# Mix stage: attention-output transpose moved to the M bank, RMS sum of squares deferred a step, probability transposes and exponentials reordered

A Trainium2 kernel in raw Bass, reviewed for correctness before it was run.

## The reference

~~~python
import jax
import jax.numpy as jnp
from jax import lax
import numpy as np
D_MODEL = 1024
BATCH = 1
SEQ = 1024
DEPTH = 1
DEC_BATCH = 1
DEC_SEQ = 64
PAST_LEN = 128
CHUNK = 64
EPS = 1e-6
A_HEADS = 8
A_HEAD_DIM = 64
A_WIDTH = A_HEADS * A_HEAD_DIM
BAND_CHUNKS = 8
BAND_PAST = BAND_CHUNKS * CHUNK
BAND_LEN = BAND_PAST + CHUNK
REL_CLIP = 128
MASK_VALUE = -1e30
R_HEADS = 4
R_KEY_DIM = 128
R_VAL_DIM = 128
R_QK_WIDTH = R_HEADS * R_KEY_DIM
R_V_WIDTH = R_HEADS * R_VAL_DIM
ROPE_BASE = 10000.0
P_HEADS = 8
P_KEYS = 128
P_EXPERTS = P_KEYS * P_KEYS
P_QUERY_DIM = 256
P_HALF = P_QUERY_DIM // 2
P_TOPK = 16
P_TOKEN_BLOCK = 128
IN_SIZES = (A_WIDTH, A_WIDTH, A_WIDTH, R_QK_WIDTH, R_QK_WIDTH, R_V_WIDTH, R_V_WIDTH, D_MODEL, D_MODEL)
IN_WIDTH = sum(IN_SIZES)
kernel_name = "streaming_band_attn_retention_peer"
def rms_norm(x, g):
    xf = x.astype(jnp.float32)
    y = xf * lax.rsqrt(jnp.mean(xf * xf, axis=-1, keepdims=True) + EPS)
    return (y * g.astype(jnp.float32)).astype(x.dtype)
def rotary(x, pos):
    half = x.shape[-1] // 2
    inv = ROPE_BASE ** (-jnp.arange(half, dtype=jnp.float32) / half)
    ang = pos.astype(jnp.float32)[:, None] * inv[None, :]
    cos = jnp.cos(ang)[None, :, None, :]
    sin = jnp.sin(ang)[None, :, None, :]
    xf = x.astype(jnp.float32)
    x1, x2 = xf[..., :half], xf[..., half:]
    return jnp.concatenate([x1 * cos - x2 * sin, x1 * sin + x2 * cos], axis=-1).astype(x.dtype)
def mixer_inputs(h, pos, w_in, q_norm_g, k_norm_g):
    B, T, _ = h.shape
    z = h @ w_in
    offs = [int(o) for o in np.cumsum(IN_SIZES)[:-1]]
    qa, ka, va, qr, kr, vr, gr, gate_a, gate_r = jnp.split(z, offs, axis=-1)
    qa = rms_norm(qa.reshape(B, T, A_HEADS, A_HEAD_DIM), q_norm_g)
    ka = rms_norm(ka.reshape(B, T, A_HEADS, A_HEAD_DIM), k_norm_g)
    va = va.reshape(B, T, A_HEADS, A_HEAD_DIM)
    qr = rotary(qr.reshape(B, T, R_HEADS, R_KEY_DIM), pos)
    kr = rotary(kr.reshape(B, T, R_HEADS, R_KEY_DIM), pos) * (R_KEY_DIM ** -0.5)
    vr = vr.reshape(B, T, R_HEADS, R_VAL_DIM)
    return qa, ka, va, qr, kr, vr, gr, gate_a, gate_r
def band_attention(q, k, v, qpos, kpos, kvalid, rel_bias):
    s = jnp.einsum('bqhd,bkhd->bhqk', q, k).astype(jnp.float32) * (A_HEAD_DIM ** -0.5)
    rel = jnp.clip(qpos[:, None] - kpos[None, :], -REL_CLIP, REL_CLIP) + REL_CLIP
    s = s + rel_bias.astype(jnp.float32)[:, rel]
    s = jnp.where(kvalid[None, None, None, :], s, MASK_VALUE)
    p = jax.nn.softmax(s, axis=-1).astype(v.dtype)
    return jnp.einsum('bhqk,bkhd->bqhd', p, v)
def attention_prompt(q, k, v, rel_bias):
    B, S, H, Dh = q.shape
    nc = S // CHUNK
    kp = jnp.pad(k, ((0, 0), (BAND_PAST, 0), (0, 0), (0, 0)))
    vp = jnp.pad(v, ((0, 0), (BAND_PAST, 0), (0, 0), (0, 0)))
    qc = q.reshape(B, nc, CHUNK, H, Dh).swapaxes(0, 1)
    local_q = jnp.arange(CHUNK)
    local_k = jnp.arange(BAND_LEN) - BAND_PAST
    def one_chunk(args):
        c, qb = args
        start = c * CHUNK
        kb = lax.dynamic_slice_in_dim(kp, start, BAND_LEN, axis=1)
        vb = lax.dynamic_slice_in_dim(vp, start, BAND_LEN, axis=1)
        kvalid = (start + local_k) >= 0
        return band_attention(qb, kb, vb, local_q, local_k, kvalid, rel_bias)
    out = lax.map(one_chunk, (jnp.arange(nc), qc))
    return out.swapaxes(0, 1).reshape(B, S, H, Dh)
def retention_block(q, k, v, state):
    L = q.shape[1]
    dt = q.dtype
    log_gamma = jnp.log1p(-(2.0 ** (-5.0 - jnp.arange(R_HEADS, dtype=jnp.float32))))
    idx = jnp.arange(L, dtype=jnp.float32)
    diff = idx[:, None] - idx[None, :]
    decay = jnp.where(diff >= 0, jnp.exp(log_gamma[:, None, None] * jnp.maximum(diff, 0.0)), 0.0)
    inner = jnp.einsum('blhd,bmhd->bhlm', q, k) * decay.astype(dt)[None]
    o = jnp.einsum('bhlm,bmhe->blhe', inner, v)
    q_decay = jnp.exp(log_gamma[None, :] * (idx[:, None] + 1.0)).astype(dt)
    o = o + jnp.einsum('blhd,bhde->blhe', q, state) * q_decay[None, :, :, None]
    k_decay = jnp.exp(log_gamma[None, :] * (L - 1.0 - idx)[:, None]).astype(dt)
    state_decay = jnp.exp(log_gamma * L).astype(dt)
    new_state = state * state_decay[None, :, None, None] + jnp.einsum('blhd,lh,blhe->bhde', k, k_decay, v)
    return o, new_state
def retention_prompt(q, k, v):
    B, S, H, dk = q.shape
    nc = S // CHUNK
    def to_chunks(a):
        return a.reshape(B, nc, CHUNK, H, a.shape[-1]).swapaxes(0, 1)
    s0 = jnp.zeros((B, H, dk, v.shape[-1]), q.dtype)
    def step(s, qkv):
        o, s_new = retention_block(qkv[0], qkv[1], qkv[2], s)
        return s_new, o
    s_fin, o = lax.scan(step, s0, (to_chunks(q), to_chunks(k), to_chunks(v)))
    return o.swapaxes(0, 1).reshape(B, S, H, v.shape[-1]), s_fin
def peer(h, w_query, sub_keys, expert_u, expert_v):
    n = h.shape[0]
    nb = -(-n // P_TOKEN_BLOCK)
    hp = jnp.pad(h, ((0, nb * P_TOKEN_BLOCK - n), (0, 0))).reshape(nb, P_TOKEN_BLOCK, D_MODEL)
    def one_block(hb):
        t = hb.shape[0]
        qry = (hb @ w_query).reshape(t, P_HEADS, 2, P_HALF)
        s = jnp.einsum('thcd,hckd->thck', qry, sub_keys).astype(jnp.float32)
        top_s, top_i = lax.top_k(s, P_TOPK)
        cand_s = (top_s[:, :, 0, :, None] + top_s[:, :, 1, None, :]).reshape(t, P_HEADS, P_TOPK * P_TOPK)
        cand_i = (top_i[:, :, 0, :, None] * P_KEYS + top_i[:, :, 1, None, :]).reshape(t, P_HEADS, P_TOPK * P_TOPK)
        best_s, best_pos = lax.top_k(cand_s, P_TOPK)
        expert = jnp.take_along_axis(cand_i, best_pos, axis=-1)
        gate = jax.nn.softmax(best_s, axis=-1)
        a = jnp.einsum('td,thkd->thk', hb, expert_u[expert]).astype(jnp.float32)
        act = (jax.nn.gelu(a, approximate=False) * gate).astype(hb.dtype)
        return jnp.einsum('thk,thkd->td', act, expert_v[expert])
    out = lax.map(one_block, hp)
    return out.reshape(nb * P_TOKEN_BLOCK, D_MODEL)[:n]
def layer_forward(x, pos, attend, retain, p):
    (mix_g, w_in, q_g, k_g, rel_b, r_g, w_ba, w_br, w_o, ffn_g, w_q, s_keys, e_u, e_v) = p
    B, T, _ = x.shape
    h = rms_norm(x, mix_g)
    qa, ka, va, qr, kr, vr, gr, gate_a, gate_r = mixer_inputs(h, pos, w_in, q_g, k_g)
    oa, k_new, v_new = attend(qa, ka, va, rel_b)
    orr, s_new = retain(qr, kr, vr)
    branch_a = oa.reshape(B, T, A_WIDTH) @ w_ba
    branch_r = (rms_norm(orr, r_g).reshape(B, T, R_V_WIDTH) * jax.nn.silu(gr)) @ w_br
    merged = jax.nn.sigmoid(gate_a) * branch_a + jax.nn.sigmoid(gate_r) * branch_r
    x = x + merged @ w_o
    h2 = rms_norm(x, ffn_g).reshape(B * T, D_MODEL)
    x = x + peer(h2, w_q, s_keys, e_u, e_v).reshape(B, T, D_MODEL)
    return x, k_new, v_new, s_new
def setup_inputs(seed: int = 0) -> dict:
    key = jax.random.key(seed)
    ks = jax.random.split(key, 20)
    f32 = jnp.float32
    def nrm(k, shape, scale):
        return jax.random.normal(k, shape, f32) * scale
    rows = min(BAND_PAST, PAST_LEN)
    return {
        "x_prompt": nrm(ks[0], (BATCH, SEQ, D_MODEL), 1.0),
        "x_sample": nrm(ks[1], (DEC_BATCH, DEC_SEQ, D_MODEL), 1.0),
        "cache_attn_k": nrm(ks[2], (DEPTH, DEC_BATCH, rows, A_HEADS, A_HEAD_DIM), 1.0),
        "cache_attn_v": nrm(ks[3], (DEPTH, DEC_BATCH, rows, A_HEADS, A_HEAD_DIM), 1.0),
        "state_retention": nrm(ks[4], (DEPTH, DEC_BATCH, R_HEADS, R_KEY_DIM, R_VAL_DIM), 0.5),
        "mix_norm_g": 1.0 + nrm(ks[5], (DEPTH, D_MODEL), 0.02),
        "w_in": nrm(ks[6], (DEPTH, D_MODEL, IN_WIDTH), D_MODEL ** -0.5),
        "attn_q_norm_g": 1.0 + nrm(ks[7], (DEPTH, A_HEAD_DIM), 0.02),
        "attn_k_norm_g": 1.0 + nrm(ks[8], (DEPTH, A_HEAD_DIM), 0.02),
        "attn_rel_bias": nrm(ks[9], (DEPTH, A_HEADS, 2 * REL_CLIP + 1), 0.1),
        "ret_out_norm_g": 1.0 + nrm(ks[10], (DEPTH, R_HEADS, R_VAL_DIM), 0.02),
        "w_branch_attn": nrm(ks[11], (DEPTH, A_WIDTH, D_MODEL), A_WIDTH ** -0.5),
        "w_branch_ret": nrm(ks[12], (DEPTH, R_V_WIDTH, D_MODEL), R_V_WIDTH ** -0.5),
        "w_out": nrm(ks[13], (DEPTH, D_MODEL, D_MODEL), D_MODEL ** -0.5),
        "ffn_norm_g": 1.0 + nrm(ks[14], (DEPTH, D_MODEL), 0.02),
        "peer_w_query": nrm(ks[15], (DEPTH, D_MODEL, P_HEADS * P_QUERY_DIM), D_MODEL ** -0.5),
        "peer_sub_keys": nrm(ks[16], (DEPTH, P_HEADS, 2, P_KEYS, P_HALF), P_HALF ** -0.5),
        "peer_expert_u": nrm(ks[17], (DEPTH, P_EXPERTS, D_MODEL), D_MODEL ** -0.5),
        "peer_expert_v": nrm(ks[18], (DEPTH, P_EXPERTS, D_MODEL), P_HEADS ** -0.5),
    }
def reference(x_prompt, x_sample, cache_attn_k, cache_attn_v, state_retention,
              mix_norm_g, w_in, attn_q_norm_g, attn_k_norm_g, attn_rel_bias, ret_out_norm_g,
              w_branch_attn, w_branch_ret, w_out, ffn_norm_g, peer_w_query, peer_sub_keys,
              peer_expert_u, peer_expert_v):
    S = x_prompt.shape[1]
    T = x_sample.shape[1]
    pos_p = jnp.arange(S)
    pos_s = PAST_LEN + jnp.arange(T)
    keep_p = min(BAND_PAST, S)
    y_p, y_s = x_prompt, x_sample
    kp_l, vp_l, sp_l, ks_l, vs_l, ss_l = [], [], [], [], [], []
    for l in range(DEPTH):
        p = (mix_norm_g[l], w_in[l], attn_q_norm_g[l], attn_k_norm_g[l], attn_rel_bias[l],
             ret_out_norm_g[l], w_branch_attn[l], w_branch_ret[l], w_out[l], ffn_norm_g[l],
             peer_w_query[l], peer_sub_keys[l], peer_expert_u[l], peer_expert_v[l])
        def attend_prompt(q, k, v, rel_b):
            o = attention_prompt(q, k, v, rel_b)
            return o, k[:, S - keep_p:], v[:, S - keep_p:]
        def retain_prompt(q, k, v):
            return retention_prompt(q, k, v)
        ck, cv, cs = cache_attn_k[l], cache_attn_v[l], state_retention[l]
        def attend_sample(q, k, v, rel_b, ck=ck, cv=cv):
            r = ck.shape[1]
            kk = jnp.concatenate([ck, k], axis=1)
            vv = jnp.concatenate([cv, v], axis=1)
            qpos = jnp.arange(T)
            kpos = jnp.concatenate([jnp.arange(r) - r, jnp.arange(T)])
            kvalid = jnp.ones((r + T,), dtype=bool)
            return band_attention(q, kk, vv, qpos, kpos, kvalid, rel_b), k, v
        def retain_sample(q, k, v, cs=cs):
            return retention_block(q, k, v, cs)
        y_p, kp, vp, sp = layer_forward(y_p, pos_p, attend_prompt, retain_prompt, p)
        y_s, kn, vn, sn = layer_forward(y_s, pos_s, attend_sample, retain_sample, p)
        kp_l.append(kp); vp_l.append(vp); sp_l.append(sp)
        ks_l.append(kn); vs_l.append(vn); ss_l.append(sn)
    return (y_p, y_s, jnp.stack(kp_l), jnp.stack(vp_l), jnp.stack(sp_l),
            jnp.stack(ks_l), jnp.stack(vs_l), jnp.stack(ss_l))
_drawn_inputs = setup_inputs
def setup_inputs(seed=0):
    import zlib
    import numpy as np
    out = dict(_drawn_inputs(seed))
    spreads = {}
    factors = {'attn_q_norm_g': 8.0,
     'attn_k_norm_g': 2.981,
     'attn_rel_bias': 3.928,
     'ret_out_norm_g': 3.522,
     'cache_attn_k': 8.0,
     'cache_attn_v': 8.0,
     'ffn_norm_g': 3.274}
    for name, (base, spread) in spreads.items():
        noise = np.random.default_rng([zlib.crc32(name.encode()), seed]).standard_normal(out[name].shape)
        drawn = base * np.exp(spread * noise) if base else spread * noise
        out[name] = jnp.asarray(drawn.astype(out[name].dtype))
    for name, factor in factors.items():
        out[name] = (out[name] * factor).astype(out[name].dtype)
    return out
~~~

## The kernel before

This version passed the check below.

Parts that the change does not touch are left out, as marked.

~~~python
import itertools
import math
from contextlib import ExitStack
import numpy as np
import concourse.bass as bass
from concourse import mybir
F32 = mybir.dt.float32
BF16 = mybir.dt.bfloat16
F32R = mybir.dt.float32r
U32 = mybir.dt.uint32
ALU = mybir.AluOpType
ACT = mybir.ActivationFunctionType
AX = mybir.AxisListType
P = 128
D = 1024
KD = D // P
SEQ, DEC, PAST = 1024, 64, 128
NP = SEQ // P
NT = NP + 1
TOK = SEQ + DEC
TPAD = NT * P
EPS = 1e-6
AH, AD = 8, 64
AW = AH * AD
BAND = 512
BT = BAND // P
CLIP = 128
MASK = -1e30
RH, RD = 4, 128
RW = RH * RD
ZW = 3 * AW + 4 * RW + 2 * D
O_A, O_R, O_G = 0, 3 * AW, 3 * AW + 4 * RW
KSCALE = float(RD) ** -0.5
PH, PK, TOPK = 8, 128, 16
HC = 2 * PH
SLOTS = PH * TOPK
LOWEST = -3.0e38
CHUNK = 64
NS = 3
N0 = NS * P
HS = 64
S0 = N0 + HS
TD = TOK - S0
NTD = TD // P
CHOSEN = NS * SLOTS + SLOTS // 2
CHUNKS = ((0, 16), (16, 32), (32, 64), (64, 128))
# ... lines 47 to 53 left out
class Stage:
# ... lines 55 to 63 left out
    def sb(self, name, shape, dt=F32, side=None):
        return self.ctx.enter_context(self.nc.sbuf_tensor(f"{self.name}_{name}", shape, dt, side=side))
    def pb(self, name, shape):
        return self.ctx.enter_context(self.nc.psum_tensor(f"{self.name}_{name}", shape, F32))
    def sem(self, name):
        self.sems.append(self.nc.alloc_semaphore(name=f"{self.name}_{name}"))
# ... lines 70 to 72 left out
def project(nc, d, early, bias_in):
    NB = ZW // 512
    GR = 3
    GN = NT // GR
    with Stage(nc, "prj") as s:
# ... lines 78 to 103 left out
        CH = KD // 2
        NORMS = tuple((i, i + 1) for i in range(GN)) + tuple((GN * g, GN * g + GN) for g in range(1, GR))
# ... lines 106 to 108 left out
        def _(sp):
# ... lines 110 to 118 left out
            for i in range(GN):
                sp.dma_start(x[:, 0, i, :], d["x"][i * P:i * P + P, :]).then_inc(tile_in[i], 16)
            sp.dma_start(ident[:, :], d["ident"]).then_inc(ident_in, 16)
            sp.dma_start(gain[:, :], across(d["mix_g"])).then_inc(gain_in, 16)
            load(0)
# ... lines 124 to 127 left out
            sp.dma_start(early[:, 0:AH * (BT + 1) * P].rearrange("p (h n) -> p h n", h=AH),
                         bass.AP(rel.tensor, rel.offset, [[1, P], [rel.shape[1], AH], [1, (BT + 1) * P]])).then_inc(bias_in, 16)
            with sp.Fori(1, NB) as b:
                load(b)
# ... lines 132 to 139 left out
        def _(act):
            z_v = d["z"].rearrange("(n p) c -> p n c", p=P)
            def squares(g):
                if g:
                    act.wait_ge(x_in[g], 16)
                for i in range(GN * g, GN * g + GN):
                    if g == 0:
                        act.wait_ge(tile_in[i], 16)
                    after(act, squared, i)
                    nc.scalar.activation(sq, x[:, g % 2, i - GN * g, :], ACT.Square, accum_out=ms[:, i:i + 1]).then_inc(squared, 1)
            def high_h(g):
                for u in range(2 * GN):
# ... lines 152 to 156 left out
            def high_w(b, slot, chunks=range(CH)):
                for c in chunks:
                    act.wait_ge(w_in[c % 2], 32 * b + 16 * (c // 2) + 16)
                    after(act, z_ready, NT * (b - 1))
                    nc.scalar.copy(w_hi[:, slot, 2 * c:2 * c + 2, :], w_raw[:, c % 2, :, :]).then_inc(w_hi_ready, 1)
            def out(b, tiles):
                for i in tiles:
                    act.wait_ge(z_ready, NT * b + i + 1)
                    after(act, z_stored[i // GN], 16 * b)
                    if i < NT - 1:
                        nc.scalar.copy(zo[:, i, :], zp[:, bank(i), :]).then_inc(z_out, 1)
                    else:
                        after(act, z_summed, b)
                        nc.scalar.copy(lo_rows[:, :], zp[DEC:P, bank(i), :]).then_inc(lo_moved, 1)
                    if i % GN == GN - 1:
                        act.wait_ge(z_out, (NT - 1) * (b + 1) if i == NT - 1 else (NT - 1) * b + i + 1)
# ... lines 173 to 205 left out
        def _(dve):
            V = nc.vector
            def norm(n):
                first, end = NORMS[n]
                g = first // GN
                dve.wait_ge(squared, end)
                V.tensor_scalar(ms[:, first:end], ms[:, first:end], 1.0 / D, EPS, ALU.mult, ALU.add).then_inc(mean_ready, 1)
                dve.wait_ge(rs_ready, n + 1)
                for i in range(first, end):
# ... lines 215 to 257 left out
        def _(pe):
            pe.wait_ge(ident_in, 16)
            passes = ((0, 0), (0, 1), (1, 0))
            def turn(g):
                for u in range(2 * GN):
                    i, c = GN * g + u // 2, u % 2
# ... lines 264 to 297 left out
def mix(nc, d, early, bias_in, late, wq_in):
    with Stage(nc, "mix") as s:
# ... lines 300 to 340 left out
        S = s.pb("S", [P, 2, 1024])
        X = s.pb("X", [P, 3, 512])
        M = s.pb("M", [P, 512])
        heads4 = lambda ap: ap.rearrange("p (h e) -> p h e", h=RH)
        four = lambda ap: ap.rearrange("p (k t) -> p k t", k=4)
        BW = (BT + 1) * P
# ... lines 347 to 387 left out
        KEPT = NP - 1 - 2
# ... lines 389 to 393 left out
        def _(sp):
            sp.sem_inc(k_stored, 16)
            sp.dma_start(ident[:, :], d["ident"]).then_inc(ident_in, 16)
            sp.dma_start(flip[:, :], d["flip"]).then_inc(ident_in, 16)
            def load_z(m):
# ... lines 399 to 418 left out
            def step(i, past):
                m = i - 1
                row = i * P if isinstance(i, int) else sp.snap((i + 1 - BT) * P)
                if has(i - 2):
                    sp.wait_ge(x2_ready, 2 * (i - 2) + 2)
                    sp.dma_start(d["x2"][at((i - 2) * P, P), :], x[:, :]).then_inc(x2_stored, 16)
                if has(m):
                    after(sp, x2_stored, 16 * m)
                    after(sp, h2_ready, m)
                    if has(i - 2) and keeps(i - 2):
                        sp.dma_start(d["h2"][at((i - 2) * P, P), :], sq[:, :]).then_inc(h2_kept, 16)
                    sp.dma_start(x[:, :], d["x"][at(m * P, P), :]).then_inc(x_in, 16)
                if has(i + 1):
# ... lines 432 to 482 left out
        def _(pool):
            nc.gpsimd.memset(half[:, :], -0.5).then_inc(halves_set, 1)
            pool.wait_ge(halves_set, 1)
            def prepare(m):
# ... lines 487 to 489 left out
                if keeps(m - 3):
                    after(pool, h2_kept, 16 * (m - 2))
                nc.gpsimd.tensor_tensor(sq[:, :], za[:, 0:2 * AW], za[:, 0:2 * AW], ALU.mult).then_inc(qk_squared, 1)
                nc.gpsimd.tensor_copy(vals[:, slot, :], za[:, 2 * AW:3 * AW]).then_inc(v_ready, 1)
                pool.wait_ge(qk_mean, m + 1)
# ... lines 495 to 512 left out
            def step(i, past):
# ... lines 514 to 520 left out
                if has(i):
# ... lines 522 to 524 left out
                    else:
                        pool.wait_ge(h2_turned, 2 * (i - 1))
                    nc.gpsimd.tensor_tensor(sq[:, 0:RW], ro[:, :], ro[:, :], ALU.mult).then_inc(r_squared, 1)
                if has(i + 1):
                    rotary(i + 1)
# ... lines 530 to 532 left out
                if has(i - 1):
                    pool.wait_ge(f_mean, i)
                    nc.gpsimd.tensor_tensor(f_rs[:, :], f_ms[:, :], half[:, 0:1], ALU.pow).then_inc(f_rs_ready, 1)
            nc.gpsimd.memset(qpad[:, :, :], 0.0).then_inc(zeros_set, 1)
            nc.gpsimd.memset(state[:, 0, :, :], 0.0).then_inc(zeros_set, 1)
# ... lines 538 to 542 left out
        def _(act):
            def prepare(m):
                if sample(m):
                    act.wait_ge(cache_turned, 1)
                    nc.scalar.copy(keysT[:, :, 0:P], four(X[:, 1, :])).then_inc(keys_ready, 1)
                slot = 1 if sample(m) else m
                act.wait_ge(q_turned, m + 1)
                act.wait_ge(zeros_set, 2)
                for odd in range(2):
                    rows = slice(64 * odd, 64 * odd + 64)
                    nc.scalar.copy(qpad[rows, odd:AH:2, :], four(X[rows, 1, :])).then_inc(q_padded, 1)
                act.wait_ge(k_turned, m + 1)
                nc.scalar.copy(keysT[:, :, at(slot * P, P)], four(X[:, 1, :])).then_inc(keys_ready, 1)
            def swish_gate(m):
                act.wait_ge(zvg_in, 16 * m + 16)
                after(act, r_ready, m)
                nc.scalar.activation(r_gate[:, :], zvg[:, RW:2 * RW], ACT.Sigmoid).then_inc(r_gate_in, 1)
            def step(i, past):
                def exp(h):
                    if has(i) and h < AH:
                        W = width(i, past)
# ... lines 564 to 566 left out
                        nc.scalar.activation(sc[:, h % 2, 0:W], sc[:, h % 2, 0:W], ACT.Exp, scale=-1.0,
                                             bias=neg_max[:, h:h + 1], accum_out=den[:, h:h + 1]).then_inc(p_ready, 1)
                def probs_out(h):
                    if has(i):
                        act.wait_ge(p_turned, AH * i + h + 1)
                        after(act, o_ready, AH * i + h - 1)
                        if sample(i):
                            nc.scalar.copy(pT[:, h % 2, 0, :], S[:, h % 2, 0:P])
                            nc.scalar.copy(pT[0:DEC, h % 2, 1, :], S[0:DEC, h % 2, P:2 * P]).then_inc(p_out, 1)
                        else:
                            nc.scalar.copy(pT[:, h % 2, 0:past + 1, :].rearrange("p k t -> p (k t)"),
                                           S[:, h % 2, 0:(past + 1) * P]).then_inc(p_out, 1)
                def h2_halves(b):
                    if has(i - 2):
# ... lines 581 to 584 left out
                        act.wait_ge(h2_turned, 2 * (i - 2) + b + 1)
                        nc.scalar.copy(part[:, 4 * b:4 * b + 4, :], four(X[:, (0, 1)[b], :])).then_inc(h2_out, 1)
                        if b == 1:
                            act.wait_ge(h2_out, 2 * (i - 2) + 2)
                            act.dma_start(d["h2T"].rearrange("(k p) t -> p k t", p=P)[:, :, at((i - 2) * P, P)], part[:, :, :]
                                          ).then_inc(h2_stored, 16)
                exp(0)
                if has(i):
                    act.wait_ge(rq_turned, i + 1)
                    after(act, ret_ready, i)
                    nc.scalar.copy(rqT[:, :, :], heads4(X[:, 2, :])).then_inc(rq_ready, 1)
                    act.wait_ge(rk_turned, i + 1)
                    nc.scalar.activation(rkT[:, :, :], heads4(X[:, 0, :]), ACT.Copy, scale=KSCALE).then_inc(rk_ready, 1)
                exp(1)
                if has(i - 1):
                    act.wait_ge(r_turned, i)
                    nc.scalar.copy(tT[:, 4:8, :], four(X[:, 1, :])).then_inc(r_out, 1)
                    act.wait_ge(oa_turned, i)
                    nc.scalar.copy(tT[:, 0:4, :], four(X[:, 2, :])).then_inc(oa_out, 1)
                probs_out(0)
                if has(i):
                    act.wait_ge(ret_ready, i + 1)
                    nc.scalar.copy(ro[:, :], X[:, 0, :]).then_inc(ret_out, 1)
                for h in range(1, 6):
                    exp(h + 1)
                    probs_out(h)
                    if h < 3:
                        h2_halves(h - 1)
                exp(7)
                probs_out(6)
                if has(i - 1):
                    for b in range(2):
                        act.wait_ge(m_turned, 2 * (i - 1) + b + 1)
                        nc.scalar.copy(tT[:, 4 * b:4 * b + 4, :], four(X[:, (0, 1)[b], :])).then_inc(m_out, 1)
                probs_out(7)
                if has(i + 1):
                    prepare(i + 1)
                if has(i):
                    act.wait_ge(zg_in, 16 * i + 16)
                    nc.scalar.activation(zg[:, :], zg[:, :], ACT.Sigmoid).then_inc(gates_ready, 1)
                if has(i + 1):
                    swish_gate(i + 1)
            swish_gate(0)
            prepare(0)
# ... lines 629 to 631 left out
        def _(dve):
            V = nc.vector
            def norms_mean(m):
                dve.wait_ge(qk_squared, m + 1)
                V.tensor_reduce(qk_ms[:, :], sq[:, :].rearrange("p (h e) -> p h e", e=AD), AX.X, ALU.add).then_inc(qk_summed, 1)
                dve.wait_ge(qk_summed, m + 1)
                V.tensor_scalar(qk_ms[:, :], qk_ms[:, :], 1.0 / AD, EPS, ALU.mult, ALU.add).then_inc(qk_mean, 1)
            def norms_scale(m):
                dve.wait_ge(qk_rs_ready, m + 1)
                if sample(m):
                    dve.wait_ge(cache_turned, 1)
                after(dve, k_turned, m)
                if not isinstance(m, int) or m > BT:
                    dve.wait_ge(k_stored, 16 * (m - BT) + 16)
                V.tensor_tensor(qk[:, :].rearrange("p (h e) -> p h e", e=AD), za[:, 0:2 * AW].rearrange("p (h e) -> p h e", e=AD),
                                qk_rs[:, :].rearrange("p (h o) -> p h o", o=1).broadcast_to([P, 2 * AH, AD]), ALU.mult
                                ).then_inc(qk_scaled, 1)
                dve.wait_ge(qk_scaled, m + 1)
                qk4 = qk[:, :].rearrange("p (c h e) -> p c h e", c=2, e=AD)
                gq = g_qk[:, :, :].rearrange("p c (o e) -> p c o e", o=1).broadcast_to([P, 2, AH, AD])
                V.tensor_tensor(qk4, qk4, gq, ALU.mult).then_inc(qk_ready, 1)
            def step(i, past):
                st = 1 if sample(i) else 0
                b0 = (BT - past) * P
                def softmax(h):
                    if has(i):
                        W = width(i, past)
                        dve.wait_ge(scores_ready, AH * i + h + 1)
                        after(dve, p_turned, AH * i + h - 1)
                        V.memset(mark[:, h:h + 1], 0.0)
                        V.tensor_tensor_reduce(out=sc[:, h % 2, 0:W], in0=S[:, h % 2, 0:W], in1=bias8[:, h, b0:b0 + W],
                                               scale=-float(AD) ** -0.5, scalar=-LOWEST, op0=ALU.add, op1=ALU.min,
                                               accum_out=neg_max[:, h:h + 1]).then_inc(softmax_in, 1)
                def gate(n):
                    if has(i - 1):
                        dve.wait_ge(gates_ready, i)
                        dve.wait_ge(branch_ready, 4 * (i - 1) + n + 1)
                        V.tensor_tensor(zg[:, n * 512:(n + 1) * 512], zg[:, n * 512:(n + 1) * 512], X[:, (2, 0, 1, 2)[n], :],
                                        ALU.mult).then_inc(gated, 1)
                softmax(0)
                softmax(1)
                if has(i - 2):
                    dve.wait_ge(f_rs_ready, i - 1)
                    V.scalar_tensor_tensor(out=sq[:, :], in0=x[:, :], scalar=f_rs[:, 0:1], in1=g_f[:, :],
                                           op0=ALU.mult, op1=ALU.mult).then_inc(h2_ready, 1)
                if has(i):
                    dve.wait_ge(rq_ready, i + 1)
                    V.tensor_tensor(rqdT[:, :, :], rqT[:, :, :], q_dec[:, :, :], ALU.mult).then_inc(rqd_ready, 1)
                    dve.wait_ge(inner_ready, i + 1)
                    V.tensor_tensor(inner[:, :, :], heads4(X[:, 0, :]), decay[:, :, :], ALU.mult).then_inc(inner_scaled, 1)
                    dve.wait_ge(r_gate_in, i + 1)
                    V.tensor_tensor(r_gate[:, :], r_gate[:, :], zvg[:, RW:2 * RW], ALU.mult).then_inc(r_silu, 1)
                softmax(2)
                if has(i):
                    dve.wait_ge(update_ready, i + 1)
                    for h in range(RH):
# ... lines 688 to 698 left out
                if has(i):
                    dve.wait_ge(r_squared, i + 1)
                    V.tensor_reduce(r_ms[:, :], heads4(sq[:, 0:RW]), AX.X, ALU.add).then_inc(r_summed, 1)
                    dve.wait_ge(r_summed, i + 1)
                    V.tensor_scalar(r_ms[:, :], r_ms[:, :], 1.0 / RD, EPS, ALU.mult, ALU.add).then_inc(r_mean, 1)
                softmax(6)
                gate(3)
# ... lines 706 to 711 left out
                if has(i):
# ... lines 713 to 719 left out
                    dve.wait_ge(r_silu, i + 1)
                    V.tensor_tensor(ro[:, :], ro[:, :], r_gate[:, :], ALU.mult).then_inc(r_ready, 1)
                    dve.wait_ge(p_ready, AH * i + AH)
                    V.reciprocal(rden[:, :], den[:, :]).then_inc(den_ready, 1)
                    dve.wait_ge(den_ready, i + 1)
                    dve.wait_ge(o_ready, AH * i + AH)
                    V.tensor_tensor(oa[:, :].rearrange("p (h e) -> p h e", e=AD), M[:, :].rearrange("p (h e) -> p h e", e=AD),
                                    rden[:, :].rearrange("p (h o) -> p h o", o=1).broadcast_to([P, AH, AD]), ALU.mult
                                    ).then_inc(oa_ready, 1)
                if has(i - 1):
                    dve.wait_ge(x_in, 16 * i)
                    for n in range(2):
                        dve.wait_ge(proj_ready, 2 * (i - 1) + n + 1)
                        V.tensor_tensor(x[:, n * 512:(n + 1) * 512], x[:, n * 512:(n + 1) * 512], X[:, (2, 0)[n], :],
                                        ALU.add).then_inc(x2_ready, 1)
                    dve.wait_ge(x2_ready, 2 * i)
                    if has(i):
                        dve.wait_ge(r_summed, i + 1)
                    V.tensor_tensor_reduce(out=sq[:, :], in0=x[:, :], in1=x[:, :], scale=1.0, scalar=0.0, op0=ALU.mult, op1=ALU.add,
                                           accum_out=f_ms[:, 0:1]).then_inc(f_squared, 1)
                    dve.wait_ge(f_squared, i)
                    V.tensor_scalar(f_ms[:, :], f_ms[:, :], 1.0 / D, EPS, ALU.mult, ALU.add).then_inc(f_mean, 1)
            for h in range(AH):
                dve.wait_ge(bias_turned, h + 1)
                V.tensor_scalar(bias8[:, h, :], S[:, h % 2, 0:BW], float(AD) ** 0.5, None, ALU.mult).then_inc(bias_set, 1)
                if h == 3:
                    norms_mean(0)
            dve.wait_ge(const_in, 7 * 16)
            norms_scale(0)
            dve.wait_ge(state_in, 16)
            dve.wait_ge(zeros_set, 2)
            dve.wait_ge(bias_set, AH)
            V.memset(bias8[0:64, :, BAND + CHUNK:BAND + P], 8 * MASK).then_inc(bias_set, 1)
            V.memset(bias8[64:128, :, 0:CHUNK], 8 * MASK).then_inc(bias_set, 1)
            dve.wait_ge(bias_set, AH + 2)
            steps(dve, step)
        @block.tensor
        def _(pe):
            def mm(out, a, b, start=True, stop=True):
                return nc.tensor.matmul(out, a, b, start=start, stop=stop)
            def turn(bank, src):
                for k in range(4):
                    last = nc.tensor.transpose(X[:, bank, k * P:(k + 1) * P], src(k), ident[:, :])
                return last
            def turn_q(m):
                if sample(m):
                    pe.wait_ge(m_out, 2 * (m - 1))
                    pe.wait_ge(cache_in, 32)
                    turn(1, lambda k: qk[:, AW + k * P:AW + (k + 1) * P]).then_inc(cache_turned, 1)
                    pe.wait_ge(keys_ready, m + 1)
                pe.wait_ge(qk_ready, m + 1)
                after(pe, m_out, 2 * (m - 1))
                turn(1, lambda k: qk[:, k * P:(k + 1) * P]).then_inc(q_turned, 1)
            def turn_k(m):
                pe.wait_ge(q_padded, 2 * m + 2)
                turn(1, lambda k: qk[:, AW + k * P:AW + (k + 1) * P]).then_inc(k_turned, 1)
            def turn_ret(m):
                pe.wait_ge(rotated, m + 1)
                after(pe, x2_ready, 2 * (m - 1) - 1)
                turn(2, lambda k: rot[:, k, :]).then_inc(rq_turned, 1)
                after(pe, x2_ready, 2 * (m - 1))
                turn(0, lambda k: rot[:, RH + k, :]).then_inc(rk_turned, 1)
            def step(i, past):
                st = 1 if sample(i) else 0
                first = 0 if isinstance(i, int) and i < BT or sample(i) else (i - BT) * P
                n_keys = past + 1
                def scores(h):
                    if has(i) and h < AH:
                        W = width(i, past)
                        after(pe, p_out, AH * i + h - 1)
                        last = mm(S[:, h % 2, 0:min(W, 512)], qpad[:, h, :], keysT[:, h // 2, at(first, min(W, 512))])
                        if W > 512:
                            last = mm(S[:, h % 2, 512:W], qpad[:, h, :], keysT[:, h // 2, at(first + 512, W - 512)])
                        last.then_inc(scores_ready, 1)
                def turn_probs(h):
                    if has(i):
                        pe.wait_ge(p_ready, AH * i + h + 1)
                        for k in range(n_keys):
                            w_ = DEC if sample(i) and k == 1 else P
                            last = nc.tensor.transpose(S[0:w_, h % 2, k * P:(k + 1) * P], sc[:, h % 2, k * P:k * P + w_], ident[:, :])
                        last.then_inc(p_turned, 1)
                def values(h):
                    if has(i):
                        pe.wait_ge(p_out, AH * i + h + 1)
                        if h == 0:
                            after(pe, oa_ready, i)
                            pe.wait_ge(v_ready, i + 1)
                        for k in range(n_keys):
                            w_ = DEC if sample(i) and k == 1 else P
                            vt = k if sample(i) or isinstance(i, int) and i < BT else i - BT + k
                            last = mm(M[:, h * AD:(h + 1) * AD], pT[0:w_, h % 2, k, :], vals[0:w_, vt, h * AD:(h + 1) * AD],
                                      start=(k == 0), stop=(k == n_keys - 1))
                        last.then_inc(o_ready, 1)
                def inner_products():
                    pe.wait_ge(rq_ready, i + 1)
                    pe.wait_ge(rk_ready, i + 1)
                    for h in range(RH):
                        last = mm(X[:, 0, h * P:(h + 1) * P], rkT[:, h, :], rqT[:, h, :])
                    last.then_inc(inner_ready, 1)
                def retention():
                    pe.wait_ge(inner_scaled, i + 1)
# ... lines 821 to 826 left out
                    last.then_inc(ret_ready, 1)
                def update():
                    pe.wait_ge(k_decayed, i + 1)
                    if has(i - 1):
                        pe.wait_ge(r_out, i)
                    for h in range(RH):
                        last = mm(X[:, 1, h * RD:(h + 1) * RD], rot[:, RH + h, :], zvg[:, h * RD:(h + 1) * RD])
                    last.then_inc(update_ready, 1)
                def branch(n):
                    if not has(i - 1):
                        return
                    if isinstance(i, int) and i == 1 and n % 2 == 0:
                        pe.wait_ge((w_a_in, w_r_in)[n // 2], 16)
                    if n == 0:
                        pe.wait_ge(oa_out, i)
                    elif n == 1 and has(i - 2):
                        pe.wait_ge(h2_out, 2 * (i - 2) + 1)
                    elif n == 1 and has(i):
                        pe.wait_ge(ret_out, i + 1)
                    elif n == 2:
                        pe.wait_ge(r_out, i)
                        if has(i - 2):
                            pe.wait_ge(h2_out, 2 * (i - 2) + 2)
                        elif has(i):
                            pe.wait_ge(state_ready, RH * i + RH)
                    elif n == 3:
                        pe.wait_ge(gated, 4 * (i - 1) + 1)
                    w, c, half_ = (w_a, w_r)[n // 2], n // 2, n % 2
                    for k in range(4):
                        last = mm(X[:, (2, 0, 1, 2)[n], :], tT[:, 4 * c + k, :], w[:, k, half_ * 512:(half_ + 1) * 512],
                                  start=(k == 0), stop=(k == 3))
                    last.then_inc(branch_ready, 1)
                def turn_h2(b):
                    if has(i - 2):
# ... lines 861 to 866 left out
                        elif has(i - 1):
                            pe.wait_ge(r_out, i)
                        turn(b, lambda k: sq[:, (4 * b + k) * P:(4 * b + k + 1) * P]).then_inc(h2_turned, 1)
                def project_half(n):
                    if has(i - 1):
# ... lines 872 to 876 left out
                            last = mm(X[:, (2, 0)[n], :], tT[:, k, :], w_o[:, n * 512:(n + 1) * 512],
                                      start=(k == 0), stop=(k == KD - 1))
                        last.then_inc(proj_ready, 1)
                if has(i):
                    pe.wait_ge(keys_ready, i + 1 + (1 if sample(i) else 0))
                scores(0)
                scores(1)
                if has(i):
                    turn_ret(i)
                if has(i - 1):
                    pe.wait_ge(r_ready, i)
                    if has(i):
                        pe.wait_ge(q_padded, 2 * i + 2)
                    turn(1, lambda k: ro[:, k * P:(k + 1) * P]).then_inc(r_turned, 1)
                    pe.wait_ge(oa_ready, i)
                    if has(i):
                        pe.wait_ge(rq_ready, i + 1)
                    else:
                        pe.wait_ge(x2_ready, 2 * (i - 2) + 2)
                    turn(2, lambda k: oa[:, k * P:(k + 1) * P]).then_inc(oa_turned, 1)
                if has(i):
                    inner_products()
                turn_probs(0)
                if has(i):
                    retention()
                scores(2)
                turn_probs(1)
                if has(i):
                    update()
                turn_h2(0)
                branch(0)
                values(0)
                scores(3)
                for h in range(2, 5):
                    turn_probs(h)
                    if h == 2:
                        turn_h2(1)
                    branch(h - 1)
                    values(h - 1)
                    scores(h + 2)
                turn_probs(5)
                values(4)
# ... lines 919 to 921 left out
                if has(i - 1):
                    pe.wait_ge(merged, i)
                    for b in range(2):
                        turn(b, lambda k: zg[:, (4 * b + k) * P:(4 * b + k + 1) * P]).then_inc(m_turned, 1)
                turn_probs(7)
                values(6)
# ... lines 928 to 945 left out
def route(nc, d, late, wq_in, h2):
    COVER = ((0, 0, 1, 16), (16, 1, 3, 8), (40, 4, 4, 4), (56, 8, 8, 1))
    assert all(any(a0 <= a < a0 + n and (a + 1) * (w + 1) > TOPK for _, a0, n, w in COVER) for a in range(TOPK))
    CANDS = 64
    SLOT = 2
    with Stage(nc, "rt") as s:
# ... lines 952 to 1001 left out
        def _(sp):
            h2_v = d["h2T"].rearrange("(k p) t -> p k t", p=P)
            for t in range(NT):
# ... lines 1005 to 1007 left out
                if t == 0:
                    sp.dma_start(keys[:, :, :], d["keys"]).then_inc(const_in, 16)
                    sp.dma_start(ident[:, :], d["ident"]).then_inc(const_in, 16)
        @block.gpsimd
        def _(pool):
# ... lines 1013 to 1047 left out
        def _(act):
            act.sem_inc(stored, 16)
            def queries_out(t, b):
                for hc in range(4 * b, 4 * b + 4):
                    act.wait_ge(q_ready, HC * t + hc + 1)
                    c = slice(0, P) if t < NT - 1 else slice(hc // PH * HS, hc // PH * HS + HS)
                    nc.scalar.copy(qT[:, t % 2, hc, c], qp[:, hc % 3, 0:c.stop - c.start]).then_inc(q_out, 1)
            def scores_out(t, b):
                act.wait_ge(s_ready, 4 * t + b + 1)
                act.wait_ge(found16, HC * t + HC)
                nc.scalar.copy(sc[:, t % SLOT, 4 * b:4 * b + 4, :].rearrange("p h k -> p (h k)"), sp_[:, b, :]).then_inc(s_out, 1)
            def exp(t):
                act.wait_ge(shifted, t + 1)
                nc.scalar.activation(shift[:, 0:heads(t), :], shift[:, 0:heads(t), :], ACT.Exp).then_inc(expd, 1)
# ... lines 1062 to 1079 left out
            def high_h2(t):
                own, all_ = dense(t)
                act.wait_ge(h2_in[t % 2], 16 * (t // 2) + 16)
                nc.scalar.copy(h2[0][:, :, all_], h2T[:, t % 2, :, own]).then_inc(h2_hi_ready, 1)
            for t in range(NT):
                for b in range(heads(t) // 2):
# ... lines 1086 to 1102 left out
        def _(dve):
            V = nc.vector
# ... lines 1105 to 1250 left out
        def _(pe):
# ... lines 1252 to 1263 left out
            def scores(t, b):
# ... lines 1265 to 1273 left out
                last.then_inc(s_ready, 1)
            def turn(t):
                if t < NS:
                    return
# ... lines 1278 to 1319 left out
def spread(nc, d, o):
    B = 8
    GROUP = 2 * B
    BANKS = 4
    with Stage(nc, "spr") as s:
# ... lines 1325 to 1344 left out
        FREE = 2
        CAST = 2 * GROUP // B
# ... lines 1347 to 1434 left out
        def _(act):
            act.sem_inc(rows_ready, CAST)
            act.sem_inc(g_out, BANKS)
            def body(t, slot, pair, n):
                act.wait_ge(g_stored[slot], 16 * pair + 16)
                def copy_rows(q, step):
                    act.wait_ge(hot_i_ready, t * (P // GROUP) + q // 2 + 1)
                    act.wait_ge(spread_ready, step + 1)
                    nc.scalar.copy(rows[:, q % 2, :, :], hot_i[:, q // 2 % 2, q % 2 * B:q % 2 * B + B, :]).then_inc(rows_ready, 1)
                def gates_out(q, step):
                    act.wait_ge(spread_ready, step + 1 + FREE)
# ... lines 1446 to 1453 left out
def experts(nc, d, h2, o):
    NQ = PK // 2
    NG = 2
    GW = TD // NG
    ND = 2 * NTD
    RING = 8
    PARTS = ((NS, SLOTS // 2),) + tuple((t, SLOTS) for t in range(NS))
    NP_ = len(PARTS)
    PHASES = 2 * NP_
    START = [sum(PARTS[r % NP_][1] for r in range(p)) for p in range(PHASES + 1)]
    PICKS = START[NP_]
    IDLE = 2
    UPS = 2 * NG * KD
    TURNING = (2, 6, 15, 24, 33, 37, 46, 55)
    FEWER = 12
# ... lines 1469 to 1474 left out
    FIRST = [max(q for q in range(NQ) if picks_of(q) and picks_of(q)[0] <= n) for n in START[:PHASES]]
    AHEAD = [n - picks_of(q)[0] for n, q in zip(START, FIRST)]
    BETWEEN = (1, 2, 1, 2, 1, 2, 2, 1, 2, 2)
    TURNS = {0: ((), (0, 0, 2, 2, 2, 2, 2, 2, 2, 2)), 1: ((1, 2, 2, 0), (2, 2, 2, 2, 2, 2)), 2: ((1, 2, 1, 2, 2, 0), (2, 2, 2, 2))}
# ... lines 1479 to 1499 left out
    with Stage(nc, "exp") as s:
# ... lines 1501 to 1620 left out
        def _(act):
            def high_u(j, o, q):
                act.wait_ge(u_in[o], 16 * q + 16)
                after(act, up_ready, NG * j - 2)
                nc.scalar.copy(u[0][:, o, :], u_raw[:, o, :]).then_inc(u_hi_ready, 1)
            def high_v(j, slot, q):
                act.wait_ge(v_in[slot % 2], 16 * q + 16)
                after(act, down_ready, ND * (q - 1))
                nc.scalar.copy(v[slot // 2][0][:, slot % 2, :], v_raw[:, slot % 2, :]).then_inc(v_hi_ready, 1)
            def gelu(j, g):
                act.wait_ge(up_ready, NG * j + g + 1)
                nc.scalar.activation(up[:, g, 0:GW], up[:, g, 0:GW], ACT.Gelu).then_inc(gelu_ready, 1)
            def high_am(j, g, half, o, q):
                act.wait_ge(prod_ready, NG * j + g + 1)
                after(act, down_ready, ND * (q - 1))
                nc.scalar.copy(am[0][:, half, o, cols(g)], up[:, g, 0:GW]).then_inc(am_hi_ready, 1)
            def turn_over(q, place):
                p = phase_of(q)
                if q == FIRST[p] and place_of(p) == place:
                    after(act, taken, START[p])
                    if p < NP_:
                        act.wait_ge(own_in[p % 2], own_loaded(p))
                        nc.scalar.copy(now[:, :], own[:, p % 2, :]).then_inc(now_set, 1)
                    elif p == NP_:
                        nc.scalar.activation(dot[:, :], dot[:, :], ACT.Gelu).then_inc(dot_gelu, 1)
                    elif p == NP_ + 1:
                        nc.scalar.copy(own[0:HS, 0, :], now[HS:P, :]).then_inc(now_out, 1)
                    else:
                        nc.scalar.copy(own[:, (p - 1) % 2, :], now[:, :]).then_inc(now_out, 1)
                if place:
                    return
# ... lines 1652 to 1715 left out
            act.wait_ge(taken, 2 * PICKS)
            nc.scalar.copy(own[:, (PHASES - 1) % 2, :], now[:, :]).then_inc(now_out, 1)
            store(PHASES - 1)
            act.wait_ge(own_stored, 16 * NP_)
        @block.vector
        def _(dve):
            V = nc.vector
# ... lines 1723 to 1751 left out
            def pick(n):
# ... lines 1753 to 1756 left out
                if n < PICKS:
                    V.tensor_tensor_reduce(out=row(n), in0=now[:, :], in1=row(n), scale=1.0, scalar=0.0,
                                           op0=ALU.mult, op1=ALU.add, accum_out=dot[:, c:c + 1]).then_inc(taken, 1)
                elif n in START:
                    V.scalar_tensor_tensor(out=now[:, :], in0=row(n), scalar=dot[:, c:c + 1],
# ... lines 1762 to 1872 left out
def program(nc, d):
    for name, shape in (("z", (TPAD, ZW)), ("x2", (TPAD, D)), ("h2T", (D, TPAD)), ("route", (P, 3, NTD * P)),
                        ("gates", (PK, PK, TD)), ("h2", (TPAD, D)), ("gate", (NS + 1, P, SLOTS))):
        d[name] = nc.dram_tensor(f"scratch_{name}", shape, F32, kind="Internal").ap()
    d["eid"] = nc.dram_tensor("scratch_eid", (NS + 1, P, SLOTS), U32, kind="Internal").ap()
# ... lines 1878 to 1891 left out
OUTPUTS = {"yp": ((SEQ, D), (1, SEQ, D)), "ys": ((DEC, D), (1, DEC, D)),
# ... lines 1893 to 1896 left out
def kernel(**inputs):
# ... lines 1898 to 1901 left out
    for name, a in {**consts(), **layout({k: np.asarray(v) for k, v in inputs.items()})}.items():
        arrays[f"in_{name}"] = np.ascontiguousarray(a)
        d[name] = nc.dram_tensor(f"in_{name}", a.shape, mybir.dt.from_np(a.dtype), kind="ExternalInput").ap()
    for name, (shape, _) in OUTPUTS.items():
        d[name] = nc.dram_tensor(f"out_{name}", shape, F32, kind="ExternalOutput").ap()
# ... lines 1907 to 1910 left out
~~~

## The change

The change shortens waiting chains in the `mix` pipeline. The transpose of the attention output `oa` goes into bank `M`, which is free once `oa` has been computed, so it need not wait for bank 2 of `X`. The squares and mean for the FFN norm move from the end of a DVE step to just after `softmax(0)` of the next step, so the next tile's softmax starts sooner. On PE, `turn_probs(0)` and `turn_probs(1)` move ahead of the retention products; on ACT, `probs_out(5)` runs before `exp(6)`.

~~~diff
--- before.py
+++ after.py
@@ -599,18 +599,20 @@
                 if has(i - 1):
                     act.wait_ge(r_turned, i)
                     nc.scalar.copy(tT[:, 4:8, :], four(X[:, 1, :])).then_inc(r_out, 1)
                     act.wait_ge(oa_turned, i)
-                    nc.scalar.copy(tT[:, 0:4, :], four(X[:, 2, :])).then_inc(oa_out, 1)
+                    nc.scalar.copy(tT[:, 0:4, :], four(M[:, :])).then_inc(oa_out, 1)
                 probs_out(0)
                 if has(i):
                     act.wait_ge(ret_ready, i + 1)
                     nc.scalar.copy(ro[:, :], X[:, 0, :]).then_inc(ret_out, 1)
-                for h in range(1, 6):
+                for h in range(1, 5):
                     exp(h + 1)
                     probs_out(h)
                     if h < 3:
                         h2_halves(h - 1)
+                probs_out(5)
+                exp(6)
                 exp(7)
                 probs_out(6)
                 if has(i - 1):
                     for b in range(2):
@@ -649,8 +651,18 @@
                 dve.wait_ge(qk_scaled, m + 1)
                 qk4 = qk[:, :].rearrange("p (c h e) -> p c h e", c=2, e=AD)
                 gq = g_qk[:, :, :].rearrange("p c (o e) -> p c o e", o=1).broadcast_to([P, 2, AH, AD])
                 V.tensor_tensor(qk4, qk4, gq, ALU.mult).then_inc(qk_ready, 1)
+            def squares(m):
+                if not has(m):
+                    return
+                dve.wait_ge(x2_ready, 2 * m + 2)
+                if has(m + 1):
+                    dve.wait_ge(r_summed, m + 2)
+                V.tensor_tensor_reduce(out=sq[:, :], in0=x[:, :], in1=x[:, :], scale=1.0, scalar=0.0, op0=ALU.mult, op1=ALU.add,
+                                       accum_out=f_ms[:, 0:1]).then_inc(f_squared, 1)
+                dve.wait_ge(f_squared, m + 1)
+                V.tensor_scalar(f_ms[:, :], f_ms[:, :], 1.0 / D, EPS, ALU.mult, ALU.add).then_inc(f_mean, 1)
             def step(i, past):
                 st = 1 if sample(i) else 0
                 b0 = (BT - past) * P
                 def softmax(h):
@@ -668,8 +680,9 @@
                         dve.wait_ge(branch_ready, 4 * (i - 1) + n + 1)
                         V.tensor_tensor(zg[:, n * 512:(n + 1) * 512], zg[:, n * 512:(n + 1) * 512], X[:, (2, 0, 1, 2)[n], :],
                                         ALU.mult).then_inc(gated, 1)
                 softmax(0)
+                squares(i - 2)
                 softmax(1)
                 if has(i - 2):
                     dve.wait_ge(f_rs_ready, i - 1)
                     V.scalar_tensor_tensor(out=sq[:, :], in0=x[:, :], scalar=f_rs[:, 0:1], in1=g_f[:, :],
@@ -731,15 +744,8 @@
                     for n in range(2):
                         dve.wait_ge(proj_ready, 2 * (i - 1) + n + 1)
                         V.tensor_tensor(x[:, n * 512:(n + 1) * 512], x[:, n * 512:(n + 1) * 512], X[:, (2, 0)[n], :],
                                         ALU.add).then_inc(x2_ready, 1)
-                    dve.wait_ge(x2_ready, 2 * i)
-                    if has(i):
-                        dve.wait_ge(r_summed, i + 1)
-                    V.tensor_tensor_reduce(out=sq[:, :], in0=x[:, :], in1=x[:, :], scale=1.0, scalar=0.0, op0=ALU.mult, op1=ALU.add,
-                                           accum_out=f_ms[:, 0:1]).then_inc(f_squared, 1)
-                    dve.wait_ge(f_squared, i)
-                    V.tensor_scalar(f_ms[:, :], f_ms[:, :], 1.0 / D, EPS, ALU.mult, ALU.add).then_inc(f_mean, 1)
             for h in range(AH):
                 dve.wait_ge(bias_turned, h + 1)
                 V.tensor_scalar(bias8[:, h, :], S[:, h % 2, 0:BW], float(AD) ** 0.5, None, ALU.mult).then_inc(bias_set, 1)
                 if h == 3:
@@ -801,9 +807,10 @@
                 def values(h):
                     if has(i):
                         pe.wait_ge(p_out, AH * i + h + 1)
                         if h == 0:
-                            after(pe, oa_ready, i)
+                            if has(i - 1):
+                                pe.wait_ge(oa_out, i)
                             pe.wait_ge(v_ready, i + 1)
                         for k in range(n_keys):
                             w_ = DEC if sample(i) and k == 1 else P
                             vt = k if sample(i) or isinstance(i, int) and i < BT else i - BT + k
@@ -838,8 +845,10 @@
                     if isinstance(i, int) and i == 1 and n % 2 == 0:
                         pe.wait_ge((w_a_in, w_r_in)[n // 2], 16)
                     if n == 0:
                         pe.wait_ge(oa_out, i)
+                        if not has(i):
+                            pe.wait_ge(x2_ready, 2 * (i - 2) + 2)
                     elif n == 1 and has(i - 2):
                         pe.wait_ge(h2_out, 2 * (i - 2) + 1)
                     elif n == 1 and has(i):
                         pe.wait_ge(ret_out, i + 1)
@@ -888,20 +897,18 @@
                     if has(i):
                         pe.wait_ge(q_padded, 2 * i + 2)
                     turn(1, lambda k: ro[:, k * P:(k + 1) * P]).then_inc(r_turned, 1)
                     pe.wait_ge(oa_ready, i)
-                    if has(i):
-                        pe.wait_ge(rq_ready, i + 1)
-                    else:
-                        pe.wait_ge(x2_ready, 2 * (i - 2) + 2)
-                    turn(2, lambda k: oa[:, k * P:(k + 1) * P]).then_inc(oa_turned, 1)
+                    for k in range(4):
+                        last = nc.tensor.transpose(M[:, k * P:(k + 1) * P], oa[:, k * P:(k + 1) * P], ident[:, :])
+                    last.then_inc(oa_turned, 1)
+                turn_probs(0)
                 if has(i):
                     inner_products()
-                turn_probs(0)
+                turn_probs(1)
                 if has(i):
                     retention()
                 scores(2)
-                turn_probs(1)
                 if has(i):
                     update()
                 turn_h2(0)
                 branch(0)
~~~

## The check

The check is the build for the chip, then a run in the instruction-level simulator with its race detector on. The run must end, and the outputs must be finite and agree with the reference within bounds. The ways it can end:

A. it passes
B. a data race: two accesses to the same memory (SBUF, PSUM or DRAM) that nothing orders, a PSUM bank conflict among them
C. a semaphore race: a wait that different increments can meet, or an increment or clear that is not ordered with a wait and can change what the wait sees
D. deadlock or hang: instructions wait on each other for ever, whether the build finds the cycle, the simulator stops, or the run times out
E. NaN or inf turns up in an output or on the way
F. wrong values: finite, but they differ from the reference by more than the check allows
G. a read of memory that was never written or still holds another tile's data, or an access out of bounds
H. the build refuses the kernel: no space, an operand or instruction that the hardware rules do not allow, or a check of the builder such as low-precision accumulation
I. the chip stops the program with an error

## The review, before the run

Notation: step `i` attends tile `i`, merges and projects tile `i-1`, and normalises tile `i-2`. There are nine tiles (0 to 8), so the steps run to 10.

**Bank M.**
- PE transposes into `M` after `pe.wait_ge(oa_ready, i)`. DVE has then read tile `i-1`'s values out of `M`, and `oa` is complete.
- ACT reads `M` after `oa_turned >= i`, and increments `oa_out`.
- The next PE write is `values(0)`, which now waits `oa_out >= i` when `has(i - 1)`. At step 0 nothing was turned, so no wait is needed.
- DVE's next read follows `o_ready`, hence follows ACT's read. All 512 columns are written before they are read.

**X bank 2 without the old waits.**
- The old oa turn waited for `rq_ready`, or for `x2_ready` in the tail. With `has(i)`, `inner_products()` still waits `rq_ready >= i+1` before `branch(0)` overwrites the bank.
- At step 9 `branch(0)` waits `x2_ready >= 2*7+2 = 16`, the value after DVE's second add for tile 7.
- `turn_ret` keeps its own `x2_ready` wait against `project_half(0)`.

**X bank 0 in the tail.**
- The removed wait also covered the read of `project_half(1)` before `turn_h2(0)` writes bank 0.
- `turn_h2` needs `sq`, so it must follow `h2_ready` 8. DVE passes `x2_ready` 16 in `squares(7)` before that instruction. The `turn_h2` waits are not shown, but the order holds if it waits for its own input.

**squares(i-2).**
- It waits `x2_ready >= 2(i-1)` and, when `has(i-1)`, `r_summed >= i`. DVE reached both in step `i-1`. For m=8 the second wait is dropped.
- `x` cannot be reloaded early: SP waits `h2_ready`. That follows `f_rs_ready`, `f_mean` and `f_squared`, in that order back.
- `f_ms` is rewritten only after DVE waited for the previous `f_rs_ready` in the previous step.
- `sq`: the previous `turn_h2` reads precede `proj_ready`, hence `x2_ready`. The retention squares are covered by `r_summed`. Pool's next write to `sq` comes after its own `f_mean` wait at the end of the step.

**Pool against DVE, the most likely deadlock.**
- Pool ends step `i-1` with `pool.wait_ge(f_mean, i-1)`, now satisfied only in DVE step `i`, after `softmax(0)`.
- That softmax needs `scores(0)`, so it needs `keys_ready`, `q_padded` and `qk_ready` for tile `i`. Their Pool part is `prepare(i)`, which has to come before the `f_mean` wait, the last thing Pool's step does.
- `rotary(i)` is also ahead of it, so `turn_ret` can proceed. `k_decayed` for tile `i` may come later, but neither `softmax(0)` nor `squares` needs it.
- DVE's h2 then waits `f_rs_ready >= i-1`, which Pool can supply. Step 10 supplies `f_mean` 9.

**PE order.**
- `turn_probs(1)` needs `exp(1)`, which needs `softmax(1)` and the rq/rk copies. `turn_ret` already fed those copies.
- `softmax(1)` asks only for `p_turned >= 8i`, from the previous step. `scores(2)` still waits `p_out >= 8i+1`.

**ACT order.**
- `probs_out(5)` needs `p_turned >= 8i+6` and `o_ready >= 8i+4`. PE gets there after `scores(6)`, which needs `p_out >= 8i+5` from `probs_out(4)`.
- `turn_probs(5)` needs only `exp(5)`, so `exp(6)` may follow. `scores(7)` needs `p_out >= 8i+6`, now available sooner.
- Increments of `p_ready` and `p_out` stay in head order. `h2_halves` is still called for h=1 and h=2.

**Shapes and numerics.** `four(M[:, :])` is [128, 4, 128], the same as the old view. The arithmetic is unchanged. Symbolic counts such as `2*m+2` follow forms already used in the loop.

**Least trust.** The deferred `f_mean` deserves it, since it stretches Pool's step across the DVE step boundary while `sq` is shared by four engines. It holds as far as the shown lines reach.

Chances: A 88%, B 4%, C 1%, D 4%, E 0.5%, F 1%, G 0.5%, H 0.7%, I 0.3%.

Forecast: A

## The result

The version passed the check. It also gave the right result on a Trainium2 chip.

## Which parts matter

Each of these was run through the same check:

- the change without its part at lines 653 to 672 (from `def step(i, past):`) of the kernel before: deadlocked ("DeadlockException: Deadlock detected! / simulate(): machine quiescent with 13 timeline(s) still parked — deadlock: /   core 0 I-1596: parked on SemWait { wait: SyncWait { sync_type: semaphore, id: 176, ant_name: Some("mix_h2_ready"), wait_mode: sem_ge_imm, wait_value: Some(1), wait_reg: None }, receive_overhead_ns: 0 }")
- the change without its part at lines 735 to 741 (from `dve.wait_ge(x2_ready, 2 * i)`) of the kernel before: failed with a data race ("RaceCondition: Single-core race (core 0) / WRITE(mix_f_ms) without proper synchronization with prior op READ(mix_f_ms) which is Pool instruction #48, but this WRITE is only synchronized with Pool instructions through #47. / Prior Instruction I-1856 :  PL TensorTensor wait:S[mix_f_mean]>=1 out=[dt.float32@mix_f_rs_set:[[1, 128], [1, 1]]] in=[dt.float32@mix_f_ms_set:[[1, 128], [1, 1]], dt.float32@mix_half_set:[[16, 128], [1, 1]]] op=AluOpType.pow  update:S[mix_f_rs_ready]++1")
- the change without its part at lines 892 to 903 (from `if has(i):`) of the kernel before: gave wrong values ("output 0 (1, 1024, 1024): relative error 6.897e-01 (under 2e-2 is asked for); farthest at (0, 338, 284): 7.559386253356934 for -0.9366981983184814 / output 1 (1, 64, 1024): relative error 4.073e+00 (under 2e-2 is asked for); farthest at (0, 18, 212): -118.92208099365234 for -0.8179706931114197 / output 2 (1, 1, 512, 8, 64): relative error 5.925e-07 (under 2e-2 is asked for); farthest at (0, 0, 61, 4, 25): -7.756346702575684 for -7.756361961364746")

## Why

The version passed the check and gave the right result on a Trainium2 chip. Three places carry most of the risk.

**Bank `M`.** PE waits `pe.wait_ge(oa_ready, i)` before transposing `oa` into `M`. DVE increments `oa_ready` with the instruction that reads the value sums out of `M`, so those sums are consumed first. ACT copies `four(M[:, :])` after `oa_turned`. In PE's order `values(0)` comes next to `M`. It waits `oa_out`, and `branch(0)`, earlier on PE, already waits `pe.wait_ge(oa_out, i)`. The wait inside `values` therefore looks redundant; dropping it was not run.

Destination and source have to move together. Without the PE part, PE still turned `oa` into `X` bank 2 while ACT read `M`. `M` then held the sums not yet divided by `den` and not transposed. The run ended with relative errors of 6.897e-01 and 4.073e+00 on outputs 0 and 1. It ended in wrong values and not a race, which fits the code: the reads and writes of `M` were still ordered.

**`f_ms` and `f_mean`.** Each tile now gets exactly one write pair to `f_ms` and one increment of `f_mean`, both in `squares(i - 2)`. In the same step DVE waits `dve.wait_ge(f_rs_ready, i - 1)`. Pool's read of that tile's `f_ms` is therefore over before the next `squares`.

- With the old block kept as well, the old block writes tile 0's mean in step 1 and `squares(0)` writes `f_ms` again in step 2, ahead of the `f_rs_ready` wait. The detector reported a WRITE of `mix_f_ms` against Pool's read, the one waiting `mix_f_mean` >= 1.
- With the new block left out, nothing shown increments `f_mean`. Pool's step ends at `pool.wait_ge(f_mean, i)`, ahead of its `f_rs_ready` increment. DVE's `f_rs_ready` wait stands ahead of its `h2_ready` increment. The run deadlocked with an instruction parked on `mix_h2_ready` >= 1. This is a missing increment, not a cycle. The message does not name the parked engine.

**`x` and `sq` across the step boundary.** `x` was already held into the next step, because `after(sp, h2_ready, m)` guards its reload and `h2_ready` comes after `squares` on DVE. For `sq`, the retention squares are covered by `dve.wait_ge(r_summed, m + 2)`. The q/k squares of tile `i` are covered too: `softmax(0)` needs scores, scores need `qk_ready`, and that needs `norms_mean`, which read `sq`. Pool could not have fallen into a cycle with this delay, or the run would not have ended.

**Bank 2 in the tail.** The wait removed with the old transpose returns in `branch(0)`. At step 9 it asks `x2_ready` >= 16, which is DVE's second add for tile 7. With `has(i)`, `inner_products` still waits `rq_ready` before `branch(0)` writes bank 2.

**Reordered work.** `turn_probs(1)` needs `exp(1)`, which ACT issues after the `rq` and `rk` copies; `turn_ret` has already fed those. `probs_out(5)` needs `exp(5)` and `values(3)`, both earlier. Each head still increments its semaphores in order.

Not settled: the ACT reorder alone, the tail wait alone and the `oa_out` wait in `values` alone were not run. Most of the waits of `turn_h2` and the place of `prepare` in Pool's step are not printed. Whether the version is faster is not shown.

## On a chip

A simulator pass does not by itself show that close-spaced instructions behave on silicon. The Trainium skill's page "VectorE: DVE Perf Modes" states that two consecutive Vector instructions with no semaphore between them can read stale data, and the code guards its own such pair with `dve.wait_ge(f_squared, m + 1)`. The one reported chip run was right; no other chip run is shown.

## The review in hindsight

The forecast was right. The deciding step was following `f_mean`, `f_rs_ready` and `h2_ready` backwards in code order and finding DVE's previous `f_rs_ready` wait ahead of every rewrite of `f_ms`. The run with both blocks kept confirms that this ordering matters. The pairing of the PE transpose with the ACT copy on `M` was also checked correctly, including that the view has the same shape.

Gaps remain. The review treats the wait in `values(0)` as what protects ACT's read of `M`, though `branch(0)` already waits `oa_out` earlier on PE. As earlier contents of `sq` it names the previous h2, read by `turn_h2`, and the retention squares, but not the q/k squares. Pool's `prepare` writes q/k squares there too, and the printed `norms_mean` and the chain to `softmax(0)` would have closed that point. Neither gap changes the result.

## What to carry to other kernels

When a producer moves to another step, check that each buffer it writes is still read before the next write, and that its semaphore is incremented exactly as often per trip as its waits count (here once per tile): the duplicate raced on `f_ms` and the missing one deadlocked. When a PSUM result moves to another bank, change the writer and every reader together, because a leftover mismatch can be fully ordered and show only as wrong values. When a wait is deleted with the instruction it stood on, list every later write it also protected and find the wait that now covers each.
